# A change to a kernel

A Trainium2 kernel in Tile. Each change is traced through the code before it is run; then its result is given, and at the end why.

## The inputs

From the reference program:

~~~python
D_MODEL = 1024
BATCH = 1
SEQ = 256
DEPTH = 2
CHUNK = 64
Q_BLOCK = 128
N_EVEN = (DEPTH + 1) // 2
N_ODD = DEPTH // 2
DN_ALPHA = (2.0 * DEPTH) ** 0.25
DN_BETA = (8.0 * DEPTH) ** -0.25
LN_EPS = 1e-5
RMS_EPS = 1e-6
GLA_HEADS = 4
GLA_DK = 64
GLA_DV = 128
GLA_GATE_RANK = 16
GLA_TAU = 16.0
GLA_QK = GLA_HEADS * GLA_DK
GLA_V = GLA_HEADS * GLA_DV
GLA_SPLITS = (GLA_QK, GLA_QK, GLA_V, GLA_V, GLA_GATE_RANK)
GLA_IN = sum(GLA_SPLITS)
GLA_OFFSETS = tuple(int(o) for o in np.cumsum(GLA_SPLITS)[:-1])
RW_HEADS = 8
RW_N = 64
RW_W = RW_HEADS * RW_N
RW_DECAY_RANK = 64
RW_A_RANK = 64
RW_GATE_RANK = 160
RW_GN_EPS = 64e-5
RW_SPLITS = (RW_W, RW_W, RW_W, RW_DECAY_RANK, RW_A_RANK, RW_GATE_RANK)
RW_IN = sum(RW_SPLITS)
RW_OFFSETS = tuple(int(o) for o in np.cumsum(RW_SPLITS)[:-1])
EVEN_IN = GLA_IN + RW_IN
EVEN_MIX = GLA_V + RW_W
MLA_HEADS = 16
MLA_NOPE = 64
MLA_ROPE = 32
MLA_V = 64
MLA_Q_RANK = 768
MLA_KV_RANK = 256
MLA_MIX = MLA_HEADS * MLA_V
HEAD_DIM = 64
def setup_inputs(seed=0):
    out = dict(first_inputs(seed))
    for name, value in second_inputs(seed + 1).items():
        if name != "x":
            out[name + "_2"] = value
    return out
def setup_inputs(seed=0):
    import zlib
    import numpy as np
    out = dict(_drawn_inputs(seed))
    spreads = {}
    factors = {'gla_gate_w2': 3.734,
     'gla_gate_b': 8.0,
     'gla_norm_g': 8.0,
     'rwkv_w2': 3.457,
     'rwkv_a0': 7.562,
     'rwkv_k_k': 8.0,
     'rwkv_k_a': 8.0,
     'rwkv_r_k': 3.765,
     'rwkv_ln_g': 8.0,
     'rwkv_ln_b': 8.0,
     'mla_q_norm_g': 8.0,
     'mla_kv_norm_g': 8.0,
     'e_norm_2': 8.0,
     'e_qk_norm_2': 8.0,
     'e_sinks_2': 14.626,
     'e_mem_norm_2': 8.0,
     'o_norm_2': 7.483,
     'o_qk_norm_2': 8.0,
     'o_mem_norm_2': 8.0}
    for name, (base, spread) in spreads.items():
        noise = np.random.default_rng([zlib.crc32(name.encode()), seed]).standard_normal(out[name].shape)
        drawn = base * np.exp(spread * noise) if base else spread * noise
        out[name] = __import__('jax').numpy.asarray(drawn.astype(out[name].dtype))
    for name, factor in factors.items():
        out[name] = (out[name] * factor).astype(out[name].dtype)
    return out
~~~

## The kernel

This version passes the check below. Parts that the changes do not touch are left out, as marked.

~~~python
import heapq
import math
from contextlib import ExitStack
import numpy as np
import concourse.bass as bass
import concourse.tile as tile
from concourse import mybir
from concourse._compat import with_exitstack
F32 = mybir.dt.float32
F32R = mybir.dt.float32r
BF16 = mybir.dt.bfloat16
I32 = mybir.dt.int32
U16 = mybir.dt.uint16
AF = mybir.ActivationFunctionType
OP = mybir.AluOpType
AX = mybir.AxisListType.X
P = 128
D = 1024
S = 256
# ... lines 20 to 24 left out
NEG = -1e30
DECAY = math.exp(-0.5)
SLOPES = [2.0 ** (-8.0 * h / 12.0) for h in range(1, 13)]
# ... lines 28 to 34 left out
AHEAD, ACROSS = 1, True
# ... lines 36 to 51 left out
        self.tag, self.group, self.words, self.dt, self.size, self.n = tag, group, words, dt, size, n
# ... lines 53 to 66 left out
    def rearrange(self, pat, **kw):
        lhs, rhs = (_groups(x) for x in pat.split("->"))
        dims = []
        for g_, n in zip(lhs, self.sh.shape):
            known = [kw.get(x) for x in g_]
            if len(g_) == 1:
                known = [n]
            elif None in known:
                q = 1
                for x in known:
                    q *= x or 1
                known[known.index(None)] = n // q
            dims += known
        names = [x for g_ in lhs for x in g_]
        size = dict(zip(names, dims))
        assert names == [x for g_ in rhs for x in g_]
        out = []
        for g_ in rhs:
            q = 1
            for x in g_:
                q *= size[x]
            out.append(q)
        sh = self.sh.reshape(out)
        assert np.shares_memory(sh, self.sh)
        return self._v(sh, "rearrange", (pat,), kw)
# ... lines 92 to 95 left out
    def bitcast(self, dt):
        return self._v(self.sh, "bitcast", (dt,), {})
    def dt(self):
        for name, args, _ in reversed(self.path):
# ... lines 100 to 110 left out
        row = self.vt.words * self.vt.size
        off = self.sh.__array_interface__["data"][0] - b.__array_interface__["data"][0]
        p0, f0 = divmod(off, row)
        span = self.vt.size
        for n, st in zip(self.sh.shape[1:], self.sh.strides[1:]):
# ... lines 116 to 143 left out
        self.plan, self.name = plan, name
# ... lines 145 to 150 left out
class Plan:
    def __init__(self):
        self.ops, self.tiles = [], []
        self.group = "m"
# ... lines 155 to 157 left out
    def tile(self, tag, words, dt, group=None):
        size = 2 if dt == BF16 else 4
        if (words, size) not in _base:
            _base[words, size] = np.empty((P, words), {2: np.int16, 4: np.int32}[size])
        vt = VT(tag, group or self.group, words, dt, size, len(self.tiles))
        self.tiles.append(vt)
        return A(vt, _base[words, size], ())
# ... lines 165 to 209 left out
    def schedule(self):
# ... lines 211 to 219 left out
        for tag, (_, n) in SLOTS.items():
# ... lines 221 to 223 left out
        wait = {}
        heap = []
        def at_head(op):
            keys = {}
# ... lines 228 to 236 left out
        def place(op):
# ... lines 238 to 240 left out
            else:
                wait.setdefault(k, []).append(op)
# ... lines 243 to 276 left out
        warm, window, act, level, last = False, 0, {}, 0.0, 0.0
# ... lines 278 to 280 left out
        while len(out) < n:
# ... lines 282 to 284 left out
            for e in ENG:
                while free_at[e] <= now and avail[e]:
# ... lines 287 to 319 left out
                    if e == "tensor":
# ... lines 321 to 333 left out
                        last = op.end
# ... lines 335 to 354 left out
                    for vt in op.new:
                        for w in wait.pop((vt.tag, vt.group), []):
# ... lines 357 to 382 left out
def cost(eng, meth, args, kw):
# ... lines 384 to 414 left out
    if meth == "reciprocal":
# ... lines 416 to 419 left out
        c += 61 * sum(isinstance(x, A) for x in args[2:4])
    if meth == "scalar_tensor_tensor":
# ... lines 422 to 427 stand in the diff
    ku = min(K, 1024 // c)
    out, k = [], 0
# ... lines 430 to 441 left out
def chunks(name, i, rows, segs):
    return [chunk(name, i, rows, s_ if isinstance(s_, list) else [s_]) for s_ in segs]
def row_blocks(name, i, rows):
    K = rows // P
    out = []
    for k in range(0, K, 2):
        nk = min(2, K - k)
# ... lines 449 to 451 left out
WTS = dict(
    lr=chunk("even_w_in", 0, D, [(3088, 288), (1536, 16)]),
    rk=chunk("even_w_in", 0, D, [(2064, 512)]),
    rr=chunk("even_w_in", 0, D, [(1552, 512)]),
    rv=chunk("even_w_in", 0, D, [(2576, 512)]),
    gqk=chunk("even_w_in", 0, D, [(0, 512)]),
    gv=chunk("even_w_in", 0, D, [(512, 512)]),
    gg=chunk("even_w_in", 0, D, [(1024, 512)]),
    me=chunk("e_w_mem_kv_2", 0, D, [(0, 512)]),
    mo=chunk("o_w_mem_kv_2", 0, D, [(0, 512)]),
    o0=row_blocks("even_w_out", 0, D),
    gu0=chunks("ffn_w_gate_up", 0, D, [[(c, 256), (FH + c, 256)] for c in range(0, FH, 256)]),
    dn0=row_blocks("ffn_w_down", 0, FH),
    in1=chunks("mla_w_in", 0, D, [(768, 288), (0, 384), (384, 384)]),
    kv1=chunks("mla_w_kv_b", 0, 256, [(c, 512) for c in range(0, 2048, 512)]),
    q1=chunks("mla_w_q_b", 0, 768, [(c, 384) for c in range(0, 1536, 384)]),
# ... lines 468 to 474 stand in the diff
)
VECS = (("mu", "rwkv_mu", 1824), ("w0", "rwkv_w0", 512), ("a0", "rwkv_a0", 512), ("kk", "rwkv_k_k", 512),
        ("ka", "rwkv_k_a", 512), ("rk", "rwkv_r_k", 512), ("lng", "rwkv_ln_g", 512), ("lnb", "rwkv_ln_b", 512),
        ("gb", "gla_gate_b", 256), ("gn", "gla_norm_g", 128), ("emem", "e_mem_norm_2", D), ("omem", "o_mem_norm_2", D),
        ("qn", "mla_q_norm_g", 768), ("kvn", "mla_kv_norm_g", 256), ("en", "e_norm_2", D), ("on", "o_norm_2", D))
COL = {}
NCOL = 0
for _name, _, _n in VECS:
    COL[_name] = NCOL
    NCOL += -(-_n // P)
COL["eqk"], COL["oqk"], COL["sinks"], COL["bf"] = NCOL, NCOL + 6, NCOL + 10, NCOL + 16
NCOL += 28
def layout(inputs):
# ... lines 488 to 494 stand in the diff
    for name, arr, n in VECS:
        v = f(arr)[0].reshape(-1)
# ... lines 497 to 505 stand in the diff
    lowr[1], lowr[2, :32] = f("rwkv_g2")[0, :P], f("rwkv_g2")[0, P:]
    lowr[2, 32:48, :256] = f("gla_gate_w2")[0]
    turned = lambda a: a.reshape(S, 4, 2, P).transpose(1, 3, 2, 0)
    return dict(x=f("x"), xturn=turned(f("x")), pos=f("positions").reshape(2, P).T, cols=cols, lowr=lowr, wall=wall,
                mem=f("mem_2"), memturn=turned(f("mem_2")), ln_g=f("ln_g"), ln_b=f("ln_b"))
class Unit:
    def __init__(self, g, raw, off, c, ks):
        self.g, self.raw, self.off, self.size, self.c, self.ks = g, raw, off, len(ks) * c, c, ks
        self.h = None
    def ready(self, eng=None):
        if self.h is not None:
# ... lines 517 to 519 left out
        self.h = g.plan.tile("w", 1024, F32R, "W")
# ... lines 521 to 551 left out
class G:
    def __init__(self, tc):
        self.tc, self.plan, self.nc_ = tc, Plan(), 0
        self.V, self.SC, self.PE, self.GP, self.SP = (Eng(self.plan, n) for n in ("vector", "scalar", "tensor", "gpsimd", "sync"))
    def C(self, shape, dt=F32):
        self.nc_ += 1
        n = 1
        for x in shape[1:]:
            n *= x
        return self.shaped(self.plan.tile(f"c{self.nc_}", n, dt), shape)
    def T(self, shape, dt=F32):
        e = 2 if dt == BF16 else 4
        n = 1
        for x in shape[1:]:
            n *= x
        tag = min((SLOTS[t][0], t) for t in ("ts", "t05", "t1", "t2") if SLOTS[t][0] >= n * e)[1]
        return self.shaped(self.plan.tile(tag, SLOTS[tag][0] // e, dt)[:, :n], shape)
# ... lines 569 to 576 left out
    def mm(self):
        return self.plan.tile("ps", 512, F32, self.plan.group + "mm")
    def ax(self):
        return self.plan.tile("ps", 512, F32)
# ... lines 581 to 591 left out
                vt.tile = (pp if vt.tag == "ps" else sb).tile([P, vt.words], vt.dt, tag=tag, name=f"v{vt.n}")
# ... lines 593 to 596 left out
def f3(ap, b):
    return ap.rearrange("p (a b) -> p a b", b=b)
def bc(ap, n):
    return ap.unsqueeze(2).broadcast_to([ap.shape[0], ap.shape[1], n])
def bmid(ap, n):
    return ap.unsqueeze(1).broadcast_to([ap.shape[0], n, ap.shape[1]])
@with_exitstack
def kernel_body(ctx: ExitStack, tc: tile.TileContext, x, xturn, pos, cols, lowr, wall, mem, memturn, ln_g, ln_b,
# ... lines 605 to 607 left out
    V, SC, PE, GP, SP = g.V, g.SC, g.PE, g.GP, g.SP
    T, C, plan = g.T, g.C, g.plan
# ... lines 610 to 612 left out
    def mm3(o, a, b, first, last):
        PE.matmul(o, a[0], b[0], start=first, stop=False)
        PE.matmul(o, a[0], b[1], start=False, stop=False)
        PE.matmul(o, a[1], b[0], start=False, stop=last)
    def mm1(o, a, b, first=True, last=True):
        PE.matmul(o, a, b, start=first, stop=last)
    iq = T([P, P], I32)
    GP.iota(iq, pattern=[[1, P]], base=0, channel_multiplier=0)
    ip = T([P, P], I32)
    GP.iota(ip, pattern=[[0, P]], base=0, channel_multiplier=1)
    ident = C([P, P])
    V.tensor_tensor(ident, ip, iq, op=OP.is_equal)
# ... lines 625 to 657 left out
    for t in range(2):
# ... lines 659 to 662 left out
        V.tensor_scalar(n_, n_, MAGIC, None, op0=OP.subtract)
        s_ = r_[:, 1]
# ... lines 665 to 672 left out
        sc_ = T([P, 2, 16])
        SC.activation(sc_, r_, AF.Sin)
        w_ = C([P, 2, 32])
        V.tensor_copy(f3(w_[:, 0], 2), bc(sc_[:, 0], 2))
        V.tensor_copy(f3(w_[:, 1], 2)[:, :, 0], sc_[:, 1])
        V.tensor_scalar(f3(w_[:, 1], 2)[:, :, 1], sc_[:, 1], -1.0, None, op0=OP.mult)
        cs.append(w_)
    cols_ = C([P, NCOL])
    SP.dma_start(cols_, cols)
    w2a2, g2t, g2u = (T([P, 512]) for _ in range(3))
    for i, t_ in enumerate((w2a2, g2t, g2u)):
        SP.dma_start(t_[0:(P, P, 48)[i]], lowr[i, 0:(P, P, 48)[i]])
    gw2 = g2u[32:48, 0:256]
    def cl(name, i=0, n=1, p=P):
# ... lines 687 to 698 stand in the diff
    levt = T([P, 7, P], BF16)
    lev = []
    for s in range(7):
        V.tensor_scalar(sh, xr, s, None, op0=OP.logical_shift_right)
        m = levt[:, s]
        V.scalar_tensor_tensor(m, sh, 1.0, gt, op0=OP.is_equal, op1=OP.mult)
        lev.append(m)
    ip64 = T([P, 64], I32)
    V.tensor_scalar(ip64, ip[:, 0:64], 63, None, op0=OP.bitwise_and)
    iq64 = iq[:, 0:64]
    m64t = T([P, 11, 64], BF16)
    id64 = m64t[:, 0]
    V.tensor_tensor(id64, ip64, iq64, op=OP.is_equal)
    up64 = m64t[:, 1]
    V.tensor_tensor(up64, iq64, ip64, op=OP.is_gt)
    lo64 = m64t[:, 3]
    V.tensor_tensor(lo64, iq64, ip64, op=OP.is_lt)
    ui64 = m64t[:, 2]
    V.tensor_tensor(ui64, iq64, ip64, op=OP.is_ge)
    xr64 = T([P, 64], I32)
    V.tensor_tensor(xr64, ip64, iq64, op=OP.bitwise_xor)
# ... lines 720 to 722 left out
        V.tensor_scalar(sh64, xr64, s, None, op0=OP.logical_shift_right)
        m = m64t[:, 4 + s]
        V.scalar_tensor_tensor(m, sh64, 1.0, lo64, op0=OP.is_equal, op1=OP.mult)
# ... lines 726 to 736 left out
    V.tensor_scalar(bones, xr, 64.0, None, op0=OP.is_lt)
# ... lines 738 to 741 left out
        GP.tensor_scalar(tmp, src, mul, eps, op0=OP.mult, op1=OP.add)
# ... lines 743 to 755 left out
    def shifted(pss, m, mu):
        nb = len(pss)
# ... lines 758 to 766 left out
    pss = [g.mm() for _ in range(3)]
# ... lines 768 to 778 left out
    V.tensor_scalar(sg1, sg1, 0.5, 0.5, op0=OP.mult, op1=OP.add)
    V.tensor_scalar(sg2, sg2, 0.5, 0.5, op0=OP.mult, op1=OP.add)
# ... lines 781 to 784 left out
    e0, e1, e2, av, bcs, bs = [], [], [], [], [], []
    for j in range(2):
        ps = g.ax()
        for d_ in range(2):
            mm1(ps[:, d_ * S:(d_ + 1) * S], w2a2[0:64, (2 * j + d_) * P:(2 * j + d_ + 1) * P], tw)
        th = T([P, 512])
        for d_ in range(2):
# ... lines 792 to 795 left out
        V.tensor_tensor_scan(b_, scan64, ld, 0.0, op0=OP.mult, op1=OP.add)
# ... lines 797 to 803 left out
        SC.activation(e2[j], bcn, AF.Exp, scale=-1.0)
        bcs.append(bcn)
        bs.append(b_)
        ps = g.ax()
        for d_ in range(2):
            mm1(ps[:, d_ * S:(d_ + 1) * S], w2a2[64:128, (2 * j + d_) * P:(2 * j + d_ + 1) * P], al)
        a_ = T([P, 512])
        for d_ in range(2):
            SC.activation(a_[:, d_ * S:(d_ + 1) * S], ps[:, d_ * S:(d_ + 1) * S], AF.Tanh, bias=half[:, 4 + 2 * j + d_:5 + 2 * j + d_], scale=0.5)
        V.tensor_scalar(a_, a_, 0.5, 0.5, op0=OP.mult, op1=OP.add)
# ... lines 814 to 824 left out
        pss = [g.mm() for _ in range(4)]
# ... lines 826 to 832 left out
        for d_ in range(2):
# ... lines 834 to 836 left out
        for d_ in range(2):
# ... lines 838 to 852 left out
    ar, bk = [], []
    gg1, gg2 = [], []
    for j in range(2):
        ps = g.ax()
        for d_ in range(2):
# ... lines 858 to 866 left out
        kp = T([P, 2, S])
        for d_ in range(2):
# ... lines 869 to 872 left out
        pr = T([P, 2, S])
        for d_ in range(2):
# ... lines 875 to 877 left out
        bv = T([P, 2, S])
        V.tensor_mul(bv, f3(psb, S), vf[j])
        psg = g.ax()
        for d_ in range(2):
# ... lines 882 to 886 left out
        for d_ in range(2):
# ... lines 888 to 894 left out
        ps = g.ax()
        for d_ in range(2):
# ... lines 897 to 908 left out
    HS = (slice(0, 64), slice(64, 128))
    PAIRS = [(hp, hs) for hp in range(4) for hs in HS]
    def sl4(ps, o=0):
        return ps[:, o:o + 256].rearrange("p (a b) -> p a b", b=64)
    def rw_gram(c):
        both = []
# ... lines 915 to 946 left out
        for hp, hs in PAIRS:
# ... lines 948 to 955 left out
        for hp, hs in PAIRS:
# ... lines 957 to 963 left out
    def rw_step(q, c, z):
        p0 = g.ax()
# ... lines 966 to 975 left out
        u_ = sl4(p1)
        for hp, hs in PAIRS:
# ... lines 978 to 996 left out
        py = g.ax()
# ... lines 998 to 1006 left out
        st, mv = T([P, 4, 6]), T([P, 4, 2])
# ... lines 1008 to 1010 left out
        rs = T([P, 4])
# ... lines 1012 to 1045 left out
    plan.group = "B"
# ... lines 1047 to 1049 left out
    def gla():
        ps = g.ax()
        for d_ in range(2):
            mm1(ps[:, d_ * S:(d_ + 1) * S], gw2[:, d_ * P:(d_ + 1) * P], glr[32:48])
        az, mn = T([P, 512]), T([P, 512])
        for d_ in range(2):
            s_ = slice(d_ * S, (d_ + 1) * S)
            SC.activation(az[:, s_], ps[:, s_], AF.Abs, bias=cl("gb", d_))
            V.tensor_scalar(mn[:, s_], ps[:, s_], cl("gb", d_), 0.0, op0=OP.add, op1=OP.min)
        SC.activation(az, az, AF.Exp, scale=-1.0)
        SC.activation(az, az, AF.Ln, bias=1.0)
# ... lines 1061 to 1063 left out
        V.tensor_tensor_scan(b_, scan128, la, 0.0, op0=OP.mult, op1=OP.add)
        qk = []
        pss = [g.mm() for _ in range(4)]
# ... lines 1067 to 1072 left out
        qf, kf_ = qk
# ... lines 1074 to 1084 left out
        for s in range(7):
# ... lines 1086 to 1090 left out
            qs, ks = T([P, 512]), T([P, 512])
# ... lines 1092 to 1096 left out
        qx, kx = T([P, 2, P]), T([P, 2, P])
# ... lines 1098 to 1100 left out
        SC.activation(kx, kx, AF.Exp, scale=-1.0 / 16)
# ... lines 1102 to 1106 left out
        plan.group = "C"
# ... lines 1108 to 1125 left out
        plan.group = "B"
        hg = C([P, 1])
        V.tensor_scalar(hg, cl("gn"), 0.5, None, op0=OP.mult)
        for t in range(2):
# ... lines 1130 to 1140 left out
            for hd in range(4):
                s_ = slice(hd * P, (hd + 1) * P)
                V.scalar_tensor_tensor(og[:, s_], po[:, s_], rs[:, hd:hd + 1], sg[t][:, s_], op0=OP.mult, op1=OP.mult)
            pt = g.ax()
            for hd in range(4):
                s_ = slice(hd * P, (hd + 1) * P)
# ... lines 1147 to 1149 left out
            V.scalar_tensor_tensor(ol, f3(pt, P), hg, oh.bitcast(F32), op0=OP.mult, op1=OP.subtract)
# ... lines 1151 to 1156 left out
    n = len(plan.ops) - r1
    for k, op in enumerate(plan.ops[r1:]):
        op.prio = r0 + (r1 - r0) * (SIDE[0] + (SIDE[1] - SIDE[0]) * k / n)
    if stop == "mix":
        g.emit(ctx)
        return
    up128 = C([P, P])
# ... lines 1164 to 1188 stand in the diff
        pt = g.ax()
        for i in range(n):
            PE.transpose(pt[:, i * P:(i + 1) * P], src4(i), ident)
        oh, ol = dst or (T([P, n, P], F32R), T([P, n, P], F32R))
        p3 = f3(pt[:, 0:n * P], P)
        if gcol is None:
            SC.activation(oh, p3, AF.Copy)
            V.tensor_sub(ol, p3, oh.bitcast(F32))
        else:
            for i in range(n):
                SC.activation(oh[:, i], p3[:, i], AF.Identity, scale=gcol(i))
                V.scalar_tensor_tensor(ol[:, i], p3[:, i], gcol(i), oh[:, i].bitcast(F32), op0=OP.mult, op1=OP.subtract)
# ... lines 1201 to 1203 left out
    def halves_t(xs, gname=None):
        ts = []
        for h in range(2):
            gc = None if gname is None else (lambda i, h=h: cl(gname, 4 * h + i))
            ts.append(split_t(lambda i, h=h: xs[h][:, i * P:(i + 1) * P], gc))
        return parts(ts)
    def sumsq(xs, scale=None):
# ... lines 1211 to 1219 left out
    def head_rms(ps, n, rst, dst):
        sq = T([P, n, 64])
        SC.activation(sq, f3(ps, 64), AF.Square, scale=rst)
        ss = T([P, n])
        V.tensor_reduce(ss, sq, axis=AX, op=OP.add)
        rs = T([P, n])
        rstd_of(rs, ss, 1.0 / 64, EPS)
        V.tensor_scalar(rs, rs, rst, None, op0=OP.mult)
        V.tensor_mul(dst, f3(ps, 64), bc(rs, 64))
    def hat_t(hat, n, w, scale):
        ts = []
        for h0 in range(0, n, 4):
            m = min(4, n - h0)
            pt = g.ax()
            for i in range(m):
                PE.transpose(pt[0:w, i * P:(i + 1) * P], hat[:, h0 + i, :], ident)
            o = T([P, m, P])
# ... lines 1237 to 1260 stand in the diff
            if sink is not None:
                V.scalar_tensor_tensor(nm, sink[:, h0:h0 + n], -1.0, nm, op0=OP.mult, op1=OP.min)
            pr = T([P, n, nk])
            for i in range(n):
                SC.activation(pr[:, i], p3[:, i], AF.Exp, bias=nm[:, i:i + 1], accum_out=sm[:, h0 + i:h0 + i + 1])
            if sink is not None:
                es = T([P, n])
                V.tensor_add(es, sink[:, h0:h0 + n], nm)
                SC.activation(es, es, AF.Exp)
                V.tensor_add(sm[:, h0:h0 + n], sm[:, h0:h0 + n], es)
            return pr
        def values(h0, n, pr):
            pt = g.ax()
            for i in range(n):
                for j in range(nb):
                    o = (i * nb + j) * P
                    PE.transpose(pt[:, o:o + P], pr[:, i, j * P:(j + 1) * P], ident)
            pT = T([P, n, nk])
            if (h0 // hb) % 2:
                SC.activation(pT, f3(pt[:, 0:n * nk], nk), AF.Copy)
# ... lines 1281 to 1287 stand in the diff
            if h0 + n == nh:
                SC.activation(un, pv[:, 0:nh // 2], AF.Copy)
        for h0 in range(0, nh, hb):
            n = min(hb, nh - h0)
            pr = weights(h0, n)
            later.setdefault(plan.group, []).append(lambda h0=h0, n=n, pr=pr: values(h0, n, pr))
            issue(AHEAD)
        if not ACROSS:
            issue(0)
    def weighted_t(w, un):
        pt = g.ax()
        for i in range(4):
            PE.transpose(pt[:, i * P:(i + 1) * P], w[:, i * P:(i + 1) * P], ident)
        y = T([P, 4, P])
        V.tensor_mul(y, f3(pt, P), un)
        oh, ol = T([P, 4, P], F32R), T([P, 4, P], F32R)
        SC.activation(oh, y, AF.Copy)
        V.tensor_sub(ol, y, oh.bitcast(F32))
        return oh, ol
    mem_kv = {}
    def memory():
        rst = []
        for t in range(2):
            mt = [T([P, 512]) for _ in range(2)]
            for h in range(2):
                SP.dma_start(mt[h], mem[0, t * P:(t + 1) * P, h * 512:(h + 1) * 512])
            rs = C([P, 1])
            rstd_of(rs, sumsq(mt), 1.0 / D, EPS)
            rst.append(rs)
# ... lines 1317 to 1323 stand in the diff
                raw = turned(memturn, i)
                oh, ol = T([P, 2, S], F32R), T([P, 2, S], F32R)
                for j in range(2):
                    gc = cl(gname, 2 * i + j)
                    SC.activation(oh[:, j], raw[:, j], AF.Identity, scale=gc)
                    V.scalar_tensor_tensor(ol[:, j], raw[:, j], gc, oh[:, j].bitcast(F32), op0=OP.mult, op1=OP.subtract)
                for t in range(2):
                    s_ = slice(t * P, (t + 1) * P)
                    for j in range(2):
# ... lines 1333 to 1343 stand in the diff
        a, b = T([P, n, 16, 2]), T([P, n, 16, 2])
        a3, b3 = a.rearrange("p n i j -> p n (i j)"), b.rearrange("p n i j -> p n (i j)")
        V.tensor_mul(a3, src, bmid(cs[t][:, 0], n))
        V.tensor_mul(b3, src, bmid(cs[t][:, 1], n))
# ... lines 1348 to 1351 left out
    def ln_tiles(i, j, mark):
        if (i, j) not in lngb:
            r = []
            for src in (ln_g, ln_b):
                t_ = g.T2(group="ln")
                for h in range(2):
                    GP.dma_start(t_[:, h], src[i, j, h * 512:(h + 1) * 512].partition_broadcast(P)).wait_for(mark)
# ... lines 1359 to 1366 left out
    kv = {}
    def colproj(xT, chs, evac, first=0):
        for ci, ch in enumerate(chs, first):
# ... lines 1370 to 1376 left out
    def rowproj(aT, units, pss, after=None):
        n = len(units)
        for k, u in enumerate(units):
            u.ready()
            wh, wl = u.w(k)
            for h in range(2):
                s_ = slice(512 * h, 512 * h + 512)
                o = len(plan.ops)
                mm3(pss[h], aT(k), (wh[:, s_], wl[:, s_]), k == 0, k == n - 1)
                if k == 0 and after:
                    plan.ops[o].wait_for(after)
            yield
    def layernorm(pss, xs, gb):
        st, mv = T([P, 2, 6]), T([P, 2])
        rs = [T([P, 512]) for _ in range(2)]
# ... lines 1392 to 1402 left out
    def pairs(t, xs, both):
        if not both:
            both += [(f3(g.plan.tile("w", 1024, F32R, "x"), S), f3(g.plan.tile("w", 1024, F32R, "x"), S)) for _ in range(2)]
        s_ = slice(t * P, (t + 1) * P)
# ... lines 1407 to 1409 left out
    def ffn(t, xs, i):
# ... lines 1411 to 1415 left out
        s_ = slice(t * P, (t + 1) * P)
# ... lines 1417 to 1431 left out
        else:
            hs = fs["h"] = []
# ... lines 1434 to 1457 left out
        pss = [g.mm(), g.mm()]
        yield from rowproj(hT, dn, pss)
        return pss
    def mla(t, xT):
        st = {}
# ... lines 1463 to 1487 left out
        kts, vs = [], []
        def evac_kv(ci, ps):
            p3 = f3(ps, P)
            hat = T([P, 4, 97])
            V.tensor_copy(hat[:, :, 0:64], p3[:, :, 0:64])
            GP.tensor_copy(hat[:, :, 64:96], bmid(khat, 4))
            GP.tensor_copy(hat[:, :, 96:97], bmid(bx[:, 1:2], 4))
            v_ = T([P, 4, 64])
            SC.activation(v_, p3[:, :, 64:128], AF.Copy)
            vs.append(v_)
            kts.append(hat_t(hat, 4, 97, 1.0))
        ckv = st["ckv"]
        kv[1, t] = (kts, vs)
        un, sm = [T([P, 4, P]) for _ in range(2)], [T([P, 8]) for _ in range(2)]
        yts = [None, None]
        def evac_q(ci, ps):
            p3 = f3(ps[:, 0:384], 96)
            hat = T([P, 4, 97])
            SC.activation(hat[:, :, 0:64], p3[:, :, 0:64], AF.Copy)
# ... lines 1507 to 1516 stand in the diff
                V.reciprocal(rc, sm[m])
                V.tensor_copy(f3(rb, 64), bc(rc, 64))
                yts[m] = weighted_t(rb, un[m])
# ... lines 1520 to 1522 left out
        pss = [g.mm(), g.mm()]
        yield from rowproj(parts(yts), wts["o1"], pss, plan.ops[st["mark"]] if MARK else None)
        return pss
    def gated(t, xs, gname, chs, evac_qkv, nq, wo):
        xT = halves_t(xs, gname)
        rs, hr = C([P, 1]), C([P, 1])
        rstd_of(rs, sumsq(xs), 1.0 / D, EPS)
        GP.tensor_scalar(hr, rs, 0.5, None, op0=OP.mult)
        un, sm = [T([P, 4, P]) for _ in range(2)], [T([P, 8]) for _ in range(2)]
        yts = [None, None]
        def evac(ci, ps):
            if ci < nq:
                evac_qkv(ci, ps, rs, un, sm)
                return
            issue(0)
            h = ci - nq
            th = T([P, 512])
            SC.activation(th, ps, AF.Tanh, scale=hr)
            V.scalar_tensor_tensor(th, th, 1.0, ps, op0=OP.add, op1=OP.mult)
            rc = T([P, 8])
            V.reciprocal(rc, sm[h])
            V.tensor_scalar(rc, rc, hr, None, op0=OP.mult)
            V.tensor_mul(f3(th, 64), f3(th, 64), bc(rc, 64))
            yts[h] = weighted_t(th, un[h])
        yield from colproj(xT, chs, evac)
        pss = [g.mm(), g.mm()]
        yield from rowproj(parts(yts), wo, pss)
        res = []
        for h in range(2):
            o = T([P, 512])
            V.tensor_add(o, xs[h], pss[h])
# ... lines 1554 to 1598 stand in the diff
        st = {}
        def hat12(name, i):
            if name not in st:
                st[name] = T([P, 6, 66]), T([P, 6, 66])
            return st[name][i // 6][:, i % 6, 0:64]
        def put(name, ps, h0, n, rs):
            sq = T([P, n, 64])
            SC.activation(sq, f3(ps, 64), AF.Square, scale=rs)
            ss, r_ = T([P, n]), T([P, n])
            V.tensor_reduce(ss, sq, axis=AX, op=OP.add)
            rstd_of(r_, ss, 1.0 / 64, EPS)
            V.tensor_scalar(r_, r_, rs, None, op0=OP.mult)
            if name not in st:
                st[name] = [T([P, 4, 66]) for _ in range(3)]
            for a in range(0, n, 4):
                V.tensor_mul(st[name][(h0 + a) // 4][:, :, 0:64], f3(ps, 64)[:, a:a + 4], bc(r_[:, a:a + 4], 64))
                hat = st[name][(h0 + a) // 4]
                c_ = st["c"][:, h0 + a:h0 + a + 4].unsqueeze(2)
                on = ones[:, 0:4].unsqueeze(2)
                if name == "q":
                    GP.tensor_copy(hat[:, :, 64:65], c_)
                    GP.tensor_copy(hat[:, :, 65:66], on)
                    sc_ = qsc[0:66, 6:7]
                else:
                    GP.tensor_copy(hat[:, :, 64:65], on)
                    GP.tensor_scalar(hat[:, :, 65:66], c_, -1.0, None, op0=OP.mult)
                    sc_ = cl("oqk", 1, 1, 66)
                st[name, (h0 + a) // 4] = hat_t(hat, 4, 66, sc_)
        def evac(ci, ps, rs, un, sm):
# ... lines 1628 to 1644 left out
            elif ci == 1:
                put("q", ps, 0, 8, rs)
            elif ci == 2:
                put("q", ps[:, 0:256], 8, 4, rs)
                put("k", ps[:, 256:512], 0, 4, rs)
            elif ci == 3:
                put("k", ps, 4, 8, rs)
            elif ci == 4:
                for j in range(2):
                    v_ = T([P, 4, 64])
                    SC.activation(v_, f3(ps[:, j * 256:(j + 1) * 256], 64), AF.Identity, scale=rs)
                    st["v", j] = v_
# ... lines 1657 to 1665 stand in the diff
    def tapx(name, t, xs):
        if taps and name in taps:
            for h in range(2):
                SC.dma_start(taps[name][t * P:(t + 1) * P, h * 512:(h + 1) * 512], xs[h])
    def stream(t):
        plan.group = str(t)
        pss = [g.mm(), g.mm()]
        mark = oT[t][0][0].vt.acc[0][0]
        yield from rowproj(parts(oT[t]), wts["o0"], pss)
        xs = [T([P, 512]) for _ in range(2)]
# ... lines 1676 to 1680 left out
        pss = yield from ffn(t, xs, 0)
# ... lines 1682 to 1686 left out
        pss = yield from mla(t, halves_t(xs))
# ... lines 1688 to 1692 left out
        pss = yield from ffn(t, xs, 1)
# ... lines 1694 to 1732 left out
~~~

## The check

Each version is built for the chip and then run in the instruction-level simulator with its race detector on. The run must end, and the outputs must be finite and agree with the reference within bounds. A version can fail by a data race, a semaphore race, a deadlock, NaN or inf, wrong values, a read of memory that it has not written, or a refusal by the build. The simulator fills memory that was never written with NaN and refuses most reads of bytes that still belong to an earlier tile. Tile gives a tile its slot at its first write; tiles of one tag take their slots in the order in which the code first writes them, while other ready work may be reordered; a deadlock over slots is found when the kernel is built.

## Change 1, to the kernel above

~~~diff
--- before.py
+++ after.py
@@ -422,6 +422,7 @@
         c += 61 * isinstance(args[2], A)
     return c
 LABEL = None
+HEADS_A = [0, 3, 1, 4, 2, 5]
 PIECES = []
 def chunk(name, i, rows, segs):
     K, c = rows // P, sum(n for _, n in segs)
@@ -468,7 +469,8 @@
     o1=row_blocks("mla_w_out", 0, D),
     gu1=chunks("ffn_w_gate_up", 1, D, [[(c, 256), (FH + c, 256)] for c in range(0, FH, 256)]),
     dn1=row_blocks("ffn_w_down", 1, FH),
-    in2=chunks("e_w_in_2", 0, D, [(c, 512) for c in range(0, 3072, 512)]),
+    in2=chunks("e_w_in_2", 0, D, [[(64 * h, 64) for h in HEADS_A] + [(384, 128)], (512, 512), (1024, 512), (1536, 512),
+                                  [(2048 + 64 * h, 64) for h in HEADS_A] + [(2432, 128)], (2560, 512)]),
     o2=row_blocks("e_w_out_2", 0, D),
     in3=chunks("o_w_in_2", 0, D, [(2048, 268), (0, 512), (512, 512), (1024, 512), (1536, 512), (2316, 256), (2572, 512), (3084, 512)]),
     o3=row_blocks("o_w_out_2", 0, D),
@@ -488,7 +490,10 @@
     f = lambda n: np.asarray(inputs[n])
     wall = np.zeros((len(PIECES), P, 2048), np.float32)
     for j, (name, i, k, nk, segs) in enumerate(PIECES):
-        w = f(name)[i][k * P:(k + nk) * P]
+        w = f(name)[i]
+        if name == "e_w_out_2":
+            w = np.concatenate([w[64 * h:64 * h + 64] for h in HEADS_A] + [w[384:]])
+        w = w[k * P:(k + nk) * P]
         w = np.concatenate([w[:, a:a + n] for a, n in segs], 1)
         wall[j, :, :nk * w.shape[1]] = w.reshape(nk, P, -1).transpose(1, 0, 2).reshape(P, -1)
     cols = np.ones((P, NCOL), np.float32)
@@ -497,9 +502,10 @@
         for a in range(0, n, P):
             m = min(P, n - a)
             cols[:m, COL[name] + a // P] = v[a:a + m]
-    cols[:64, COL["eqk"]:COL["eqk"] + 6] = f("e_qk_norm_2")[0].T
-    cols[:64, COL["oqk"]:COL["oqk"] + 4] = f("o_qk_norm_2")[0].T
-    cols[:, COL["sinks"]:COL["sinks"] + 6] = f("e_sinks_2")[0]
+    for u in range(2):
+        cols[64 * u:64 * u + 64, COL["eqk"]:COL["eqk"] + 6] = f("e_qk_norm_2")[0].T
+        cols[64 * u:64 * u + 64, COL["oqk"] + 2 * u:COL["oqk"] + 4] = f("o_qk_norm_2")[0].T[:, 2 * u:]
+    cols[:, COL["sinks"]:COL["sinks"] + 6] = f("e_sinks_2")[0][HEADS_A]
     cols[:, COL["bf"]:COL["bf"] + 12] = f("o_b_f_2")[0]
     lowr = np.zeros((3, P, 512), np.float32)
     lowr[0, :64], lowr[0, 64:] = f("rwkv_w2")[0], f("rwkv_a2")[0]
@@ -687,12 +693,10 @@
         return cols_[0:p, COL[name] + i:COL[name] + i + n]
     identb = C([P, P], BF16)
     V.tensor_copy(identb, ident)
-    gt = T([P, P])
+    gt = C([P, P])
     V.tensor_tensor(gt, iq, ip, op=OP.is_gt)
     causb = C([P, P], BF16)
     V.tensor_scalar(causb, gt, NEG, None, op0=OP.mult)
-    winb = C([P, P], BF16)
-    V.tensor_scalar(winb, gt, -NEG, NEG, op0=OP.mult, op1=OP.add)
     xr = T([P, P], I32)
     V.tensor_tensor(xr, ip, iq, op=OP.bitwise_xor)
     sh = T([P, P], I32)
@@ -1164,25 +1168,23 @@
     V.tensor_tensor(up128, iq, ip, op=OP.is_ge)
     ones = C([P, P])
     GP.memset(ones, 1.0)
-    tok = C([P, 2])
-    V.tensor_copy(tok[:, 0:1], ip[:, 0:1])
-    V.tensor_scalar(tok[:, 1:2], tok[:, 0:1], 128.0, None, op0=OP.add)
-    qx = C([P, 2, 12, 2])
-    kx = C([P, 2, 2])
-    for t in range(2):
-        for h in range(12):
-            GP.memset(qx[:, t, h, 0:1], SLOPES[h])
-            GP.tensor_scalar(qx[:, t, h, 1:2], tok[:, t:t + 1], -SLOPES[h], None, op0=OP.mult)
-        GP.tensor_copy(kx[:, t, 0:1], tok[:, t:t + 1])
-        GP.memset(kx[:, t, 1:2], 1.0)
+    tok = C([P, 1])
+    V.tensor_copy(tok, ip[:, 0:1])
+    df, far = T([P, P]), T([P, P])
+    V.tensor_tensor(df, ip, iq, op=OP.subtract)
+    dwin, dall = C([P, 256]), C([P, 256])
+    V.tensor_scalar(far, df, -1.0, -128.0, op0=OP.mult, op1=OP.add)
+    V.tensor_copy(dall[:, 0:P], far)
+    V.tensor_scalar(dwin[:, 0:P], gt, 1e32, -1e32, op0=OP.mult, op1=OP.add)
+    V.tensor_add(dwin[:, 0:P], dwin[:, 0:P], far)
+    for d_ in (dwin, dall):
+        V.scalar_tensor_tensor(d_[:, P:256], gt, -1e32, df, op0=OP.mult, op1=OP.subtract)
     bx = C([P, 2])
-    V.tensor_scalar(bx[:, 0:1], tok[:, 0:1], 63.5, None, op0=OP.is_lt)
-    V.tensor_scalar(bx[:, 1:2], tok[:, 0:1], 63.5, NEG, op0=OP.is_gt, op1=OP.mult)
-    zx = C([P, 2])
-    GP.memset(zx, 0.0)
+    V.tensor_scalar(bx[:, 0:1], tok, 63.5, None, op0=OP.is_lt)
+    V.tensor_scalar(bx[:, 1:2], tok, 63.5, NEG, op0=OP.is_gt, op1=OP.mult)
     qsc = C([P, 10])
-    V.tensor_copy(qsc, cols_[:, COL["eqk"]:COL["eqk"] + 10])
-    V.tensor_scalar(qsc[0:64, :], qsc[0:64, :], 0.125, None, op0=OP.mult)
+    V.tensor_scalar(qsc, cols_[:, COL["eqk"]:COL["eqk"] + 10], 0.125, None, op0=OP.mult)
+    GP.memset(qsc[64:P, 6:7], 1.0)
     sinks = cl("sinks", 0, 6)
     bfb = cl("bf", 0, 12)
     def split_t(src4, gcol=None, n=4, dst=None):
@@ -1237,24 +1239,44 @@
             SC.activation(o[0:w], f3(pt[0:w, 0:m * P], P), AF.Identity, scale=scale)
             ts.append(o)
         return lambda h: ts[h // 4][:, h % 4, :]
+    def pairs_t(hat, n, scale, hi, lo=None):
+        h2 = hat.rearrange("p a b -> p (a b)")
+        for p0 in range(0, n // 2, 4):
+            m = min(4, n // 2 - p0)
+            pt = g.ax()
+            for i in range(m):
+                PE.transpose(pt[:, i * P:(i + 1) * P], h2[:, (p0 + i) * P:(p0 + i + 1) * P], ident)
+            p3 = f3(pt[:, 0:m * P], P)
+            h_ = hi[:, p0:p0 + m]
+            SC.activation(h_, p3, AF.Identity, scale=scale)
+            if lo is not None:
+                V.scalar_tensor_tensor(lo[:, p0:p0 + m], p3, scale, h_.bitcast(F32), op0=OP.mult, op1=OP.subtract)
+    def dot3(o, qs, ks, h, kp=None):
+        hs, kp = HS[h % 2], h // 2 if kp is None else kp
+        r = [a[hs, kp].rearrange("p a b -> p (a b)") for a in ks]
+        mm3(o, [a[hs, h // 2] for a in qs], r, True, True)
     later = {}
     def issue(n):
         todo = later.setdefault(plan.group, [])
         while len(todo) > n:
             todo.pop(0)()
-    def attend(nh, q, keys, un, sm, sink=None):
-        nb = len(keys)
+    def by_blocks(q, keys):
+        def scores(h, o):
+            for j, (k, rows_, mask) in enumerate(keys):
+                o_ = o[:, j * P:(j + 1) * P]
+                PE.matmul(o_, q(h)[0:rows_], k(h)[0:rows_], start=True, stop=mask is None)
+                if mask is not None:
+                    PE.matmul(o_, identb, mask, start=False, stop=True)
+        return scores
+    def attend(nh, scores, vals, un, sm, sink=None):
+        nb = len(vals)
         nk = nb * P
         hb = 512 // nk
         pv = f3(g.ax(), P)
         def weights(h0, n):
             ps = g.ax()
             for i in range(n):
-                for j, (kf_, _, rows_, mask) in enumerate(keys):
-                    o = ps[:, i * nk + j * P:i * nk + (j + 1) * P]
-                    PE.matmul(o, q(h0 + i)[0:rows_], kf_(h0 + i)[0:rows_], start=True, stop=mask is None)
-                    if mask is not None:
-                        PE.matmul(o, identb, mask, start=False, stop=True)
+                scores(h0 + i, ps[:, i * nk:(i + 1) * nk])
             p3 = f3(ps[:, 0:n * nk], nk)
             nm = T([P, n])
             V.tensor_reduce(nm, p3, axis=AX, op=OP.max, negate=True)
@@ -1281,7 +1303,7 @@
             else:
                 V.tensor_copy(pT, f3(pt[:, 0:n * nk], nk))
             for i in range(0, n, 2):
-                for j, (_, vf_, _, _) in enumerate(keys):
+                for j, vf_ in enumerate(vals):
                     for u in range(2):
                         h = h0 + i + u
                         mm1(pv[64 * u:64 * u + 64, h // 2], vf_(h), pT[:, i + u, j * P:(j + 1) * P], j == 0, j == nb - 1)
@@ -1317,7 +1339,7 @@
         for name, gname, w, kc in (("e", "emem", "me", COL["eqk"] + 5), ("o", "omem", "mo", COL["oqk"] + 3)):
             ch = Chunk(g, WTS[w])
             mv = T([P, 2, 256])
-            kts = []
+            mk = [T([P, 2, 2, P], F32R) for _ in range(2)]
             pss = [g.mm(), g.mm()]
             for i, u in enumerate(ch.units):
                 u.ready(GP)
@@ -1333,11 +1355,10 @@
                         mm3(pss[t], (oh[:, j, s_], ol[:, j, s_]), u.w(2 * i + j), i == j == 0, i == 3 and j == 1)
             for t in range(2):
                 SC.activation(mv[:, t], pss[t][:, 256:512], AF.Identity, scale=rst[t])
-                hat = T([P, 4, 66])
-                head_rms(pss[t][:, 0:256], 4, rst[t], hat[:, :, 0:64])
-                GP.tensor_copy(hat[:, :, 64:66], bmid(zx, 4))
-                kts.append(hat_t(hat, 4, 66, cols_[0:66, kc:kc + 1]))
-            mem_kv[name] = [((lambda h, t=t, kts=kts: kts[t](h)), (lambda h, t=t, mv=mv: mv[:, t, h * 64:(h + 1) * 64]), 64, None) for t in range(2)]
+                hat = T([P, 4, 64])
+                head_rms(pss[t][:, 0:256], 4, rst[t], hat)
+                pairs_t(hat, 4, cols_[:, kc:kc + 1], *[a[:, :, t] for a in mk])
+            mem_kv[name] = mk, [(lambda h, t=t, mv=mv: mv[:, t, h * 64:(h + 1) * 64]) for t in range(2)]
     plan.group = "M"
     memory()
     def rope(dst, src, n, t):
@@ -1507,10 +1528,11 @@
             rope(hat[:, :, 64:96], p3[:, :, 64:96], 4, t)
             GP.tensor_copy(hat[:, :, 96:97], bmid(bx[:, 0:1], 4))
             q = hat_t(hat, 4, 97, 96.0 ** -0.5)
-            keys = [((lambda h, u=u: kv[1, u][0][ci](h)), (lambda h, u=u: kv[1, u][1][ci][:, h]), 97 if u == t else 96, None) for u in range(t + 1)]
+            keys = [((lambda h, u=u: kv[1, u][0][ci](h)), 97 if u == t else 96, None) for u in range(t + 1)]
+            vals = [(lambda h, u=u: kv[1, u][1][ci][:, h]) for u in range(t + 1)]
             m, o = ci // 2, 4 * (ci % 2)
             st["mark"] = len(plan.ops) + MARK
-            attend(4, q, keys, un[m][:, o // 2:o // 2 + 2], sm[m][:, o:o + 4])
+            attend(4, by_blocks(q, keys), vals, un[m][:, o // 2:o // 2 + 2], sm[m][:, o:o + 4])
             if ci % 2:
                 rc, rb = T([P, 8]), T([P, 512])
                 issue(0)
@@ -1554,45 +1576,63 @@
             res.append(o)
         return res
     def mem_attend(t, name, ps, qi, rs, un, sm):
-        hat = T([P, 4, 66])
-        head_rms(ps, 4, rs, hat[:, :, 0:64])
-        GP.tensor_copy(hat[:, :, 64:66], bmid(zx, 4))
-        attend(4, hat_t(hat, 4, 66, qsc[0:66, qi:qi + 1]), mem_kv[name], un[1][:, 2:4], sm[1][:, 4:8])
+        hat = T([P, 4, 64])
+        head_rms(ps, 4, rs, hat)
+        q = [T([P, 2, P], F32R) for _ in range(2)]
+        pairs_t(hat, 4, qsc[:, qi:qi + 1], *q)
+        mk, mv = mem_kv[name]
+        attend(4, lambda h, o: dot3(o, q, mk, h), mv, un[1][:, 2:4], sm[1][:, 4:8])
+    def biased(q, k, slopes, dist, t, kp=lambda h: h // 2):
+        def scores(h, o):
+            if t:
+                dot3(o, q, k, h, kp(h))
+            else:
+                mm1(o, q[HS[h % 2], h // 2], k[HS[h % 2], kp(h)])
+            V.scalar_tensor_tensor(o, dist[:, P - t * P:256], slopes[h], o, op0=OP.mult, op1=OP.add)
+        return scores
     def even(t, xs):
         st = {}
+        def keys(name, hat, n, gc):
+            if t == 0:
+                kv[name] = [T([P, n // 2, 2, P], F32R) if n < 6 else f3(g.plan.tile("w", 1024, F32R), P)[:, 0:6].rearrange("p (a t) b -> p a t b", t=2) for _ in range(2)]
+            pairs_t(hat, n, gc, *[a[:, :, t] for a in kv[name]])
+            if t:
+                return kv[name]
+            k = T([P, n // 2, P])
+            V.tensor_add(k, kv[name][0][:, :, 0].bitcast(F32), kv[name][1][:, :, 0].bitcast(F32))
+            return k
+        def queries(hat, n, gc):
+            q = [T([P, n // 2, P], F32R if t else F32) for _ in range(t + 1)]
+            pairs_t(hat, n, gc, *q)
+            return q if t else q[0]
         def evac(ci, ps, rs, un, sm):
             if ci == 0:
-                hat = T([P, 6, 66])
-                hk = T([P, 2, 66])
-                GP.tensor_copy(hat[:, :, 64:66], qx[:, t, 0:6])
-                GP.tensor_copy(hk[:, :, 64:66], bmid(kx[:, t], 2))
-                head_rms(ps[:, 0:384], 6, rs, hat[:, :, 0:64])
-                head_rms(ps[:, 384:512], 2, rs, hk[:, :, 0:64])
-                st["aq"] = hat_t(hat, 6, 66, qsc[0:66, 0:1])
-                st["ak"] = hat_t(hk, 2, 66, cl("eqk", 1, 1, 66))
+                hat, hk = T([P, 6, 64]), T([P, 2, 64])
+                head_rms(ps[:, 0:384], 6, rs, hat)
+                head_rms(ps[:, 384:512], 2, rs, hk)
+                st["aq"] = queries(hat, 6, qsc[:, 0:1])
+                st["ak"] = keys("ak", hk, 2, cl("eqk", 1))
             elif ci == 1:
-                st["av"] = T([P, 2, 64])
-                SC.activation(st["av"], f3(ps[:, 0:128], 64), AF.Identity, scale=rs)
-                kv[2, "a", t] = (st["ak"], st["av"])
-                hat = T([P, 6, 66])
-                GP.tensor_copy(hat[:, :, 64:66], qx[:, t, 6:12])
-                head_rms(ps[:, 128:512], 6, rs, hat[:, :, 0:64])
-                keys = [((lambda h, u=u: kv[2, "a", u][0](h // 3)), (lambda h, u=u: kv[2, "a", u][1][:, h // 3]), 66, causb if u == t else winb) for u in range(t + 1)]
-                attend(6, st["aq"], keys, un[0][:, 0:3], sm[0][:, 0:6], sinks)
-                st["bq"] = hat_t(hat, 6, 66, qsc[0:66, 2:3])
+                kv["av", t] = T([P, 2, 64])
+                SC.activation(kv["av", t], f3(ps[:, 0:128], 64), AF.Identity, scale=rs)
+                hat = T([P, 6, 64])
+                head_rms(ps[:, 128:512], 6, rs, hat)
+                vals = [(lambda h, u=u: kv["av", u][:, h % 2]) for u in range(t + 1)]
+                attend(6, biased(st["aq"], st["ak"], [SLOPES[h] for h in HEADS_A], dwin, t, lambda h: 0), vals,
+                       un[0][:, 0:3], sm[0][:, 0:6], sinks)
+                st["bq"] = queries(hat, 6, qsc[:, 2:3])
             elif ci == 2:
-                hat = T([P, 6, 66])
-                GP.tensor_copy(hat[:, :, 64:66], bmid(kx[:, t], 6))
-                head_rms(ps[:, 0:384], 6, rs, hat[:, :, 0:64])
-                st["bk"] = hat_t(hat, 6, 66, cl("eqk", 3, 1, 66))
-                st["bv"] = T([P, 6, 64])
-                SC.activation(st["bv"][:, 0:2], f3(ps[:, 384:512], 64), AF.Identity, scale=rs)
+                hat = T([P, 6, 64])
+                head_rms(ps[:, 0:384], 6, rs, hat)
+                st["bk"] = keys("bk", hat, 6, cl("eqk", 3))
+                kv["bv", t] = T([P, 6, 64])
+                SC.activation(kv["bv", t][:, 0:2], f3(ps[:, 384:512], 64), AF.Identity, scale=rs)
             else:
-                SC.activation(st["bv"][:, 2:6], f3(ps[:, 0:256], 64), AF.Identity, scale=rs)
-                kv[2, "b", t] = (st["bk"], st["bv"])
+                SC.activation(kv["bv", t][:, 2:6], f3(ps[:, 0:256], 64), AF.Identity, scale=rs)
+                sc_ = biased(st["bq"], st["bk"], SLOPES[6:], dall, t)
                 for h0, n, u_, s_ in ((0, 2, un[0][:, 3:4], sm[0][:, 6:8]), (2, 4, un[1][:, 0:2], sm[1][:, 0:4])):
-                    keys = [((lambda h, u=u, h0=h0: kv[2, "b", u][0](h0 + h)), (lambda h, u=u, h0=h0: kv[2, "b", u][1][:, h0 + h]), 66, causb if u == t else None) for u in range(t + 1)]
-                    attend(n, lambda h, h0=h0: st["bq"](h0 + h), keys, u_, s_)
+                    vals = [(lambda h, u=u, h0=h0: kv["bv", u][:, h0 + h]) for u in range(t + 1)]
+                    attend(n, lambda h, o, h0=h0: sc_(h0 + h, o), vals, u_, s_)
                 mem_attend(t, "e", ps[:, 256:512], 4, rs, un, sm)
         return (yield from gated(t, xs, "en", wts["in2"], evac, 4, wts["o2"]))
     def odd(t, xs):
@@ -1657,9 +1697,10 @@
                 for j in range(3):
                     kv[3, t, j] = (st["k", j], st["v", j])
                 for j in range(3):
-                    keys = [((lambda h, u=u, j=j: kv[3, u, j][0](h)), (lambda h, u=u, j=j: kv[3, u, j][1][:, h]), 66, causb if u == t else None) for u in range(t + 1)]
+                    keys = [((lambda h, u=u, j=j: kv[3, u, j][0](h)), 66, causb if u == t else None) for u in range(t + 1)]
+                    vals = [(lambda h, u=u, j=j: kv[3, u, j][1][:, h]) for u in range(t + 1)]
                     m, o = j // 2, 4 * (j % 2)
-                    attend(4, st["q", j], keys, un[m][:, o // 2:o // 2 + 2], sm[m][:, o:o + 4])
+                    attend(4, by_blocks(st["q", j], keys), vals, un[m][:, o // 2:o // 2 + 2], sm[m][:, o:o + 4])
             else:
                 mem_attend(t, "o", ps[:, 0:256], 8, rs, un, sm)
         return (yield from gated(t, xs, "on", wts["in3"], evac, 6, wts["o3"]))
~~~

### Trace

1. Hunks in order.
- `HEADS_A = [0, 3, 1, 4, 2, 5]`: new constant.
- `in2`: chunks 0 and 4 take their first 384 columns in `HEADS_A` order.
- `layout`: the first 384 rows of `e_w_out_2` are permuted. `eqk` gains go to partitions 0:64 and 64:128, `oqk` columns 2:4 likewise. Sinks are permuted.
- `gt` moves from `T` to `C`; `winb` is removed.
- `qx`, `kx`, `zx` are removed. `df`, `far` (tag t05-size temporaries), `dwin`, `dall` [128, 256] are added. `qsc` is scaled on all partitions, then patched by a GpSimd memset.
- `pairs_t`, `dot3`, `by_blocks` are new; `attend` takes `scores` and `vals`.
- `values` loops over `vals`.
- `memory`: keys go to `mk`, two F32R tiles [128, 2, 2, 128].
- `mla`: same keys through `by_blocks`.
- `mem_attend`, `biased`, `even`: 64-wide heads in pairs, bias added in PSUM by VectorE, two new "w" tiles.
- `odd`: same keys through `by_blocks`.

2. Does the permutation close? Position p holds head `HEADS_A[p]`: positions 0..5 are heads 0,3,1,4,2,5, whose kv head `h // 3` is 0,1,0,1,0,1, equal to `p % 2`. `pairs_t` of `hk` (n=2) puts kv head 0 on partitions 0:64 and kv head 1 on 64:128, pair 0. `HS[h % 2]` with `lambda h: 0` and `kv["av", u][:, h % 2]` match this. Slopes, sinks, gate columns (2048 + 64h) and `e_w_out_2` rows follow the same order. Chunk widths stay 6·64 + 128 = 512.

3. Is the bias right? `ip` = i (query row), `iq` = j, `df` = i − j, `gt` = (j > i). The old score term was slope·(tok_k − tok_q). `far` = j − i − 128, the earlier block for t=1. `dwin[:, 0:P]` = gt·1e32 − 1e32 + far: exactly `far` where j > i, −1e32 elsewhere, the mask of the old `winb`. `d_[:, P:256]` = −1e32·gt − df: j − i on and below the diagonal. For t=0 `dist[:, 128:256]` meets nk = 128; for t=1 `dist[:, 0:256]` meets nk = 256 with keys laid out (t b). The smallest slope is 2^-8, so a masked score is about −4e29: finite, and its exponential is 0. Every row keeps its diagonal.

4. Scale columns. `cols` starts as ones. `qsc` column 6 is `oqk` column 0, read as `qsc[0:66, 6:7]`; rows 64 and 65 were 1 before, become 0.125 by the new scale and return to 1.0 by `GP.memset(qsc[64:P, 6:7], 1.0)`. This is an SBUF write after VectorE's write of the same tile, a tracked dependency. For u=1 the `oqk` write starts at `COL["oqk"] + 2`, so column 1 keeps ones at rows 64:66 for `cl("oqk", 1, 1, 66)`. Columns 0, 2, 4, 8 of `qsc` and `kc` = eqk+5, oqk+3 carry the gains on both halves.

5. Who writes the new tiles before reading? `mk[a][:, :, t]` is written for t = 0, 1 in `memory`, before any `mem_attend`. In `even`, `kv["ak"]` is created under `if t == 0`; stream 0 reads only `[:, :, 0]`, which its `pairs_t` has just written. Stream 1 reads both halves after writing `[:, :, 1]`. That needs stream 0's evac to be traced first; the stream driver is left out, and the old code needed the same order for `kv[2, "a", u]`. `gt` is read after line 1163, hence its move to `C`. `iq` and `ip` are read beside `V.tensor_tensor(up128, iq, ip, ...)`, so they are live.

6. Operand legality. `dot3`'s moving operand `a[hs, kp]` merges (t b) contiguously into 256 columns; both operands start at partition 0 or both at 64. For t=0 `mm1` takes F32 on both sides. `V.scalar_tensor_tensor(o, dist, slopes[h], o)` has one PSUM tensor input and writes fp32, which the Trainium skill's "PSUM — Partial Sum Buffer" allows. `V.tensor_add(k, ...)` has both inputs at partition 0. The F32R hi/lo writes have the form of `split_t`. Stream 0's `keys` reads them as `bitcast(F32)`.

7. Accumulation flags. Each `dot3` is start, middle, stop on its own columns. Head 1's `start=True` clears the bits of bank `ps` after head 0's group has finished, since matmuls complete in program order; data is not cleared. No matmul without start follows the VectorE write into `o`. The values survive.

8. PSUM banks of the scores. `ps = g.ax()` is one [128, 512] fp32 tile, one bank. In `mem_attend`, nb = 2, nk = 256, hb = 2. Trip h0=0: head 0 has `hs` = 0:64, K = 64, row tile at 0, output `ps[:, 0:256]` on all 128 partitions. Head 1 has `hs` = 64:128, row tile at 64, output `ps[:, 256:512]`, the same bank and the same four quadrants. Trip h0=2 repeats this with heads 2 and 3 in a fresh bank. The Trainium skill's "PSUM — Partial Sum Buffer" states that different row tiles cannot access one bank at the same time, that software must synchronise them, and that such writes into one bank × quadrant raise the collision error. The Trainium skill's "TensorE: Matmul & The Clock Gate" states that matmuls in distinct row groups run concurrently, starting about 4 ns apart; program order of completion does not prevent the overlap.

9. Does anything separate heads 0 and 1 there? `scores` is `lambda h, o: dot3(o, q, mk, h)`, with no other engine's instruction. Head 0's last matmul reads `q[1]`, `mk[0]`; head 1's first reads `q[0]`, `mk[0]`, all ready, so it waits on nothing from head 0. The columns are disjoint, and Tile gives two TensorE instructions queue order only. The old code read `[0:rows_]` from partition 0 for every head, one row tile throughout. The printed code that uses both halves, `mm1(..., w2a2[0:64, ...], tw)` and `mm1(..., w2a2[64:128, ...], al)`, takes a separate `ps = g.ax()` for each. The `PAIRS` loops slice by `hs`, but their matmuls are left out. `schedule` is mostly left out too; it may slip another stream's matmul between the two, and no printed line forces that.

10. The same question in `biased`. Heads alternate halves in one bank (t=0: hb = 4, heads 0..3; t=1: hb = 2). After each head VectorE reads and writes `o` in that bank, and Tile serialises same-bank pairs of two engines. If the emitted order keeps matmul, add, matmul, a semaphore wait separates the row tiles; if `schedule` emits both heads' matmuls first, the conflict of step 8 appears here as well.

11. `values` writes `pv[64 * u:64 * u + 64, h // 2]`: column tiles on different quadrants, unchanged. `mla` and `odd` emit the same matmuls as before.

12. Slots. Group "W" gains two long-lived "w" tiles for `kv["bk"]`? `g.plan.tile("w", 1024, F32R)` has no group argument, so they fall in stream 0's group; 6·128 = 768 of 1024 words are used. `SLOTS` and the group limits are left out, so neither a slot deadlock nor a space total can be derived. Constants grow by about 2.5 KiB per partition less the removed tiles.

13. Weighing. Values, writes before reads and operands close in steps 2 to 7. The fault that the printed lines show is in steps 8 and 9: in `mem_attend`, TensorE writes from row tiles 0 and 64 go to one bank × quadrant with no wait between them, in each of the calls. A slot deadlock at build would come earlier but rests on unseen lines. The forecast is a PSUM bank conflict, reported as a data race; a pass needs unseen ordering between these matmuls.

Verdict before the run: it fails with a data race (chance of passing: 36 in 100).

### Result

The version failed with a data race.

~~~text
PsumBankConflict: PSUM bank conflict (core 0): PE WRITE(v1712_9016) and the earlier PE WRITE(v1712_9016) both use PSUM bank 5, partitions 0-31, and nothing orders them: the earlier instruction is PE instruction #5224 and engine PE is only synchronized with PE instructions through #5208. PSUM collision: two Tensor Engine matmuls from different row tiles (stationary operands at SBUF partitions 0 and 64, tiling mode 64x128) write the same PSUM bank quadrant (partitions 0-127 and 0-127) without ordering. The PE array runs different row tiles of one tiling mode concurrently; on trn2 this is NRT error 1004 (PSUM_COLLISION) at 4 or more fp32 columns per matmul and silently wrong sums at 1-2 columns.
Prior Instruction I-9033 :  PE Matmult wait:S[DVE_49]>=1022 out=[dt.float32@v1712_9016_set:[[512, 128], [1, 256]]] in=[dt.float32r@v492_2682_set:[[512, 64], [1, 256]], dt.float32r@v1709_9026_set:[[256, 64], [1, 128]]] start_tensor_calc=False stop_tensor_calc=True tile_size=(64, 128) tile_position=(0, 0) 
Current Instruction I-9034 :  PE Matmult out=[dt.float32@v1712_9016_set+256:[[512, 128], [1, 256]]] in=[dt.float32r@v492_2682_set+32768:[[512, 64], [1, 256]], dt.float32r@v1708_9007_set+16384:[[256, 64], [1, 128]]] start_tensor_calc=True stop_tensor_calc=False tile_size=(64, 128) tile_position=(64, 0) 
~~~

## Trying a fix

Steps 8 and 9 found it: v1712 is the score tile `ps`, v492 is in `mk`, v1709 and v1708 are `q`. I-9033 ends the head at tile_position (0, 0), I-9034 starts the next at (64, 0), without a wait, in bank 5.

~~~diff
--- before.py
+++ after.py
@@ -1228,5 +1228,8 @@
         rstd_of(rs, ss, 1.0 / 64, EPS)
         V.tensor_scalar(rs, rs, rst, None, op0=OP.mult)
-        V.tensor_mul(dst, f3(ps, 64), bc(rs, 64))
+        dst = dst if isinstance(dst, list) else [dst]
+        m = n // len(dst)
+        for i, d in enumerate(dst):
+            V.tensor_mul(d, f3(ps, 64)[:, i * m:(i + 1) * m], bc(rs[:, i * m:(i + 1) * m], 64))
     def hat_t(hat, n, w, scale):
         ts = []
@@ -1356,7 +1359,7 @@
             for t in range(2):
                 SC.activation(mv[:, t], pss[t][:, 256:512], AF.Identity, scale=rst[t])
-                hat = T([P, 4, 64])
-                head_rms(pss[t][:, 0:256], 4, rst[t], hat)
-                pairs_t(hat, 4, cols_[:, kc:kc + 1], *[a[:, :, t] for a in mk])
+                hat = T([P, 2, 2, 64])
+                head_rms(pss[t][:, 0:256], 4, rst[t], [hat[:, :, u] for u in range(2)])
+                pairs_t(hat.rearrange("p a b c -> p (a b) c"), 4, cols_[:, kc:kc + 1], *[a[:, :, t] for a in mk])
             mem_kv[name] = mk, [(lambda h, t=t, mv=mv: mv[:, t, h * 64:(h + 1) * 64]) for t in range(2)]
     plan.group = "M"
@@ -1577,10 +1580,10 @@
         return res
     def mem_attend(t, name, ps, qi, rs, un, sm):
-        hat = T([P, 4, 64])
-        head_rms(ps, 4, rs, hat)
+        hat = T([P, 2, 2, 64])
+        head_rms(ps, 4, rs, [hat[:, :, u] for u in range(2)])
         q = [T([P, 2, P], F32R) for _ in range(2)]
-        pairs_t(hat, 4, qsc[:, qi:qi + 1], *q)
+        pairs_t(hat.rearrange("p a b c -> p (a b) c"), 4, qsc[:, qi:qi + 1], *q)
         mk, mv = mem_kv[name]
-        attend(4, lambda h, o: dot3(o, q, mk, h), mv, un[1][:, 2:4], sm[1][:, 4:8])
+        attend(4, lambda h, o: dot3(o, q, mk, 2 * (h % 2) + h // 2), mv, un[1][:, 2:4], sm[1][:, 4:8])
     def biased(q, k, slopes, dist, t, kp=lambda h: h // 2):
         def scores(h, o):
~~~

Heads 0 and 1 now lie on partitions 0:64, heads 2 and 3 on 64:128, for queries and keys alike, so each two-head bank of `mem_attend` sees one row tile. Values and sums keep their head order. No tile is added; two `V.tensor_mul` of two heads replace one of four. `biased` still alternates halves, with VectorE's add between heads; its safety rests on the unseen order of `schedule`. Accuracy remains untested. A pass is likelier than not. Chance of passing: 76 in 100.

The patched version passed the check.

The run confirms that the score banks of `mem_attend` no longer mix row tiles in an unordered way, and that queries, keys and values still match; the patched version was not run on a chip. It cures the fault without an added wait or tile. It adds one `V.tensor_mul` per call. `biased` still alternates halves; it passed, but that rests on an emitted order which the printed lines do not guarantee.

## Why change 1 failed

The rule is the one cited in step 8, with the message's conditions: different row tiles of one tiling mode may not write one PSUM bank and quadrant at once, and software must order them. Before the change the score matmuls of the printed `attend` all read `[0:rows_]` from partition 0, a single row tile, so queue order was enough. A chip would be harmed: the message gives error 1004 at this width.

The trace in hindsight. Steps 8 and 9 decided it. Which call collided, "e" or "o", the message does not say.

Step 7 is false in "after head 0's group has finished": the next head's first matmul, with its start flag, is not held until that group ends. Its conclusion "The values survive" therefore does not follow, and step 13 leaned on it in counting steps 2 to 7 as closed.

Step 11 is false in "`odd` emit the same matmuls as before": `odd` calls `mem_attend(t, "o", ...)`, which now uses `dot3`.

Settled by the runs: no slot deadlock or space refusal at build (step 12), and the emitted program has no wait between the pair (step 9). Step 10's conflict did not appear in the patched version, which leaves `biased` as it was, so the emitted order kept its halves apart there; no printed line guarantees that order. Step 1's "t05", step 5's stream order and step 12's group rested on left-out lines.

To carry over. When matmuls contract over different row tiles, as here over partitions 0:64 and 64:128, check which PSUM bank and quadrants each one writes. Writes from two row tiles of one tiling mode into one bank and quadrant must be ordered by a wait, direct or through another engine's instruction, or by an explicit drain, or else go to separate banks or quadrants or be brought to one row tile, as the patch does; disjoint columns and queue order do not suffice.
